# A change to a kernel

A Trainium2 kernel in Tile. Each change is traced through the code before it is run; then its result is given, and at the end why.

## The inputs

From the reference program:

~~~python
D_MODEL = 1024
BATCH = 1
SEQ = 512
DEPTH = 2
N_A_LAYERS = DEPTH // 2
N_B_LAYERS = DEPTH - N_A_LAYERS
HEAD_DIM = 64
MIX_WIDTH = D_MODEL
MEM_HEADS = 4
MEM_WIDTH = MEM_HEADS * HEAD_DIM
MAIN_WIDTH = MIX_WIDTH - MEM_WIDTH
CHUNK = 128
A_GROUPS = 6
A_GROUP_DIM = MAIN_WIDTH // A_GROUPS
FOX_HEADS = MAIN_WIDTH // HEAD_DIM
Q_BLOCK = 128
N_MEM = 256
D_FF = -(-8 * D_MODEL // (3 * 256)) * 256
RMS_EPS = 1e-6
LN_EPS = 1e-5
FORGET_BIAS = 4.0
DEPTH_2 = 1
CHUNK_2 = 64
EPS = 1e-6
SWA_HEADS = 16
SWA_KV_HEADS = 2
SWA_HEAD_DIM = 64
SWA_GROUP = SWA_HEADS // SWA_KV_HEADS
SWA_WINDOW = 128
SWA_WIN_CHUNKS = SWA_WINDOW // CHUNK_2
SWA_BLOCK = 128
GLA_HEADS = 4
GLA_KEY_DIM = D_MODEL // 2
GLA_VAL_DIM = D_MODEL
GLA_DK = GLA_KEY_DIM // GLA_HEADS
GLA_DV = GLA_VAL_DIM // GLA_HEADS
GLA_GATE_RANK = 16
GLA_GATE_NORM = 16.0
MEM_HEAD_DIM = 64
MEM_WIDTH_2 = MEM_HEADS * MEM_HEAD_DIM
D_FF_2 = -(-(8 * D_MODEL) // (3 * 256)) * 256
IN_COLS = int(sum(IN_SIZES))
def setup_inputs(seed=0):
    out = dict(first_inputs(seed))
    for name, value in second_inputs(seed + 1).items():
        if name != "x":
            out[name + "_2"] = value
    return out
def setup_inputs(seed=0):
    import zlib
    import numpy as np
    out = dict(_drawn_inputs(seed))
    spreads = {}
    factors = {'ln_mem': 4.836,
     'ln_v_b': 5.597,
     'b_forget': 26.472,
     'norm_mix_w_2': 8.0,
     'b_gate_2': 8.0,
     'attn_sinks_2': 8.0,
     'gla_gate_b_2': 6.169,
     'gla_norm_w_2': 8.0,
     'norm_mem_q_w_2': 8.0,
     'norm_mem_kv_w_2': 8.0,
     'norm_ffn_w_2': 7.768,
     'norm_final_w_2': 8.067}
    for name, (base, spread) in spreads.items():
        noise = np.random.default_rng([zlib.crc32(name.encode()), seed]).standard_normal(out[name].shape)
        drawn = base * np.exp(spread * noise) if base else spread * noise
        out[name] = jnp.asarray(drawn.astype(out[name].dtype))
    for name, factor in factors.items():
        out[name] = (out[name] * factor).astype(out[name].dtype)
    return out
~~~

## The kernel

This version passes the check below. Parts that the changes do not touch are left out, as marked.

~~~python
from contextlib import ExitStack
import numpy as np
import concourse.bass as bass
import concourse.tile as tile
from concourse import mybir
from concourse._compat import with_exitstack
from concourse.masks import make_identity
F32 = mybir.dt.float32
F32R = mybir.dt.float32r
BF16 = mybir.dt.bfloat16
AF = mybir.ActivationFunctionType
ALU = mybir.AluOpType
AX = mybir.AxisListType
PSUM = bass.MemoryType.PSUM
D = 1024
S = 512
NMEM = 256
MAIN = 768
FF = 2816
KT = 8
FT = FF // 128
FH = FT // 2
RMS_EPS = 1e-6
LN_EPS = 1e-5
BIG = 2.0 ** 100
HALVES = ((0, 256), (256, 512))
LNEXP, EXPTANH = "natural_log_exp_and_others", "exp_and_others"
SILU, GELU = "silu_and_others", "gelu_apprx_tanh_and_others"
GAINS = ["mix_pre0", "mix_pre1", "mix_post0", "mix_post1", "ffn_pre0", "ffn_pre1", "ffn_post0",
         "ffn_post1", "mem0", "mem1", "shared", "mix2", "memq2", "memkv2", "ffn2", "final2"]
GC = {n: 8 * i for i, n in enumerate(GAINS)}
C_BGATE = 8 * len(GAINS)
C_BGLA = C_BGATE + 16
C_GNORM = C_BGLA + 4
NCOL = C_GNORM + 2
class Job:
    def __init__(self, key, ap, kw, nk, lo):
        self.key, self.ap, self.kw, self.nk, self.lo = key, ap, kw, nk, lo
        self.grouped = None
        self.raw = None
        self.parts = None
def drain(g):
    for _ in g:
        pass
def chain(*gs):
    for g in gs:
        yield from g
# ... lines 48 to 50 left out
        for _ in range(na):
# ... lines 52 to 56 left out
        for _ in range(nb):
# ... lines 58 to 63 left out
class Net:
    RAW = 4
    def __init__(self, ctx, tc, A):
        self.tc, self.nc, self.A = tc, tc.nc, A
        self.const = ctx.enter_context(tc.tile_pool(name="const", bufs=1))
        self.rawp = ctx.enter_context(tc.tile_pool(name="raw", bufs=self.RAW))
        self.tiny = ctx.enter_context(tc.tile_pool(name="tiny", bufs=3))
        self.big = ctx.enter_context(tc.tile_pool(name="big", bufs=88))
        self.psp = ctx.enter_context(tc.tile_pool(name="psum", bufs=8, space=PSUM))
        self.n = 0
        self.jobs = []
        self.ahead = 2
        self.act_set = None
        self.di = self.si = self.ui = 0
    def name(self, s):
        self.n += 1
        return f"{s}_{self.n}"
    def T(self, s="t", dt=F32):
        return self.big.tile([128, 512], dt, tag="t", name=self.name(s))
    def R(self, s="r"):
        return self.T(s, F32R)
    def P(self, s="p"):
        return self.psp.tile([128, 512], F32, tag="p", name=self.name(s))
    def Y(self, w, s="y", tag=None):
        return self.tiny.tile([128, w], F32, tag=tag or f"y{w}", name=self.name(s))
    def mm(self, out, lhsT, rhs, start, stop):
        self.nc.tensor.matmul(out=out, lhsT=lhsT, rhs=rhs, start=start, stop=stop)
    def mm3(self, out, wh, wl, ah, al, start, stop):
        self.mm(out, wh, ah, start, False)
        self.mm(out, wh, al, False, False)
        self.mm(out, wl, ah, False, stop)
    def tr(self, out, in_):
        self.nc.tensor.transpose(out, in_, self.ident)
    def act(self, out, in_, func=AF.Copy, **kw):
        self.nc.scalar.activation(out=out, in_=in_, func=func, **kw)
    def tt(self, out, in0, in1, op, eng=None):
        (eng or self.nc.vector).tensor_tensor(out=out, in0=in0, in1=in1, op=op)
    def add(self, out, a, b, eng=None):
        self.tt(out, a, b, ALU.add, eng)
    def mul(self, out, a, b, eng=None):
        self.tt(out, a, b, ALU.mult, eng)
    def sub(self, out, a, b, eng=None):
        self.tt(out, a, b, ALU.subtract, eng)
    def stt(self, out, in0, scalar, in1, op0, op1):
        self.nc.vector.scalar_tensor_tensor(out=out, in0=in0, scalar=scalar, in1=in1, op0=op0, op1=op1)
    def ts(self, out, in0, s1, s2=None, op0=ALU.mult, op1=None):
        if s2 is None:
            self.nc.vector.tensor_scalar(out=out, in0=in0, scalar1=s1, scalar2=None, op0=op0)
        else:
            self.nc.vector.tensor_scalar(out=out, in0=in0, scalar1=s1, scalar2=s2, op0=op0, op1=op1)
    def copy_r(self, out, in_):
        self.nc.sync.dma_start(out=out.bitcast(F32), in_=in_.bitcast(F32))
    def table(self, *names):
        if self.act_set not in names:
            self.act_set = names[0]
            self.nc.scalar.preload_act_table_set(names[0])
    def split(self, hi, lo, src, eng=None):
        self.act(hi, src)
        self.sub(lo, src, hi.bitcast(F32), eng)
    def split_new(self, src, s="s", eng=None):
        hi, lo = self.R(s + "h"), self.R(s + "l")
        self.split(hi, lo, src, eng)
        return hi, lo
    def g(self, name, k):
        c = GC[name] + k
        return self.gains[:, c:c + 1]
    def job(self, key, ap, kw, nk, lo="v"):
        self.jobs.append(Job(key, ap, kw, nk, lo))
    def _dma(self):
        j = self.jobs[self.di]
        self.di += 1
        n = j.kw * j.nk
        j.raw = self.rawp.tile([128, 1024], F32, tag="raw", name=self.name("raw"))
        self.nc.sync.dma_start(out=j.raw[:, :n], in_=j.ap)
    def _split(self):
# ... lines 139 to 142 left out
        eng = self.nc.gpsimd if j.lo == "g" else None
# ... lines 144 to 151 left out
        j.raw = None
    def prefetch(self, splits):
        while self.si < min(len(self.jobs), splits):
            while self.di < min(len(self.jobs), self.si + self.RAW):
                self._dma()
            self._split()
        while self.di < min(len(self.jobs), self.si + self.RAW):
            self._dma()
    def use(self, key):
        j = self.jobs[self.ui]
        assert j.key == key, (j.key, key)
        self.ui += 1
        n = min(self.ui + self.ahead, len(self.jobs))
        while n < len(self.jobs) and self.jobs[n - 1].grouped and self.jobs[n].grouped == self.jobs[n - 1].grouped:
            n += 1
        self.prefetch(n)
        parts, j.parts = j.parts, None
        return parts
    def proj(self, outs, a, evac, toks=((0, S),), step=2, order=None):
        ws = []
        for keys in outs:
            w = []
            for key in keys:
                w += self.use(key)
            ws.append(w)
        order = order or list(range(len(a)))
        cnt = 0
        for t0, t1 in toks:
            pss = [self.P("pj") for _ in ws]
            for k in order:
                ah, al = a[k]
                for i, w in enumerate(ws):
                    self.mm3(pss[i][:, t0:t1], w[k][0], w[k][1], ah[:, t0:t1], al[:, t0:t1],
                             k == order[0], k == order[-1])
                    cnt += 1
                    if cnt % step == 0:
                        yield
            for i in range(len(ws)):
                evac(i, pss[i], t0, t1)
            yield "end"
    def rchain(self, acc_list, t0, t1, r):
        self.rchain_end(self.rchain_start(acc_list, t0, t1, r))
    def rchain_start(self, acc_list, t0, t1, r):
        return self.rchain_act(self.rchain_sum(acc_list, t0, t1), r)
    def rchain_sum(self, acc_list, t0, t1):
        ps = self.P("ss")
        c = slice(t0, t1)
        n = len(acc_list)
        for i, a in enumerate(acc_list):
            self.mm(ps[:, c], self.ones, a, i == 0, i == n - 1)
        return ps, c
    def rchain_act(self, state, r):
        ps, c = state
        v, l = self.T("v"), self.T("l")
        self.table(LNEXP)
        self.act(l[:, c], ps[:, c], AF.Ln, scale=1.0 / D, bias=self.eps6)
        self.act(l[:, c], l[:, c], AF.Exp, scale=-0.5)
        self.act(v[:, c], ps[:, c], AF.Identity, scale=1.0 / D, bias=self.eps6)
        return v, l, r, c
    def rchain_end(self, state):
        v, l, r, c = state
        t = self.T("t")
        self.stt(t[:, c], l[:, c], -0.5, l[:, c], ALU.mult, ALU.mult)
        self.mul(t[:, c], t[:, c], v[:, c])
        self.stt(r[:, c], t[:, c], 1.5, l[:, c], ALU.add, ALU.mult)
    def rtok(self, r, out, n=4):
        ps = self.P("rt")
        for i in range(n):
            self.tr(ps[:, i * 128:(i + 1) * 128], r[:, i * 128:(i + 1) * 128])
        self.nc.vector.tensor_copy(out=out.rearrange("p (n o) -> p n o", o=1),
                                   in_=ps.rearrange("p (n c) -> p n c", c=128)[:, :n, 0:1])
    def small_rsqrt(self, out, v, w):
        l, t = self.Y(w), self.Y(w)
        self.table(LNEXP)
        self.act(l, v, AF.Ln)
        self.act(l, l, AF.Exp, scale=-0.5)
        self.stt(t, l, -0.5, l, ALU.mult, ALU.mult)
        self.mul(t, t, v)
        self.stt(out, t, 1.5, l, ALU.add, ALU.mult)
    def pre_split(self, k, gname, hl, c):
        hi, lo = hl
        self.act(hi[:, c], self.h[k][:, c], scale=self.g(gname, k))
        self.stt(lo[:, c], self.h[k][:, c], self.g(gname, k), hi[:, c].bitcast(F32), ALU.mult, ALU.subtract)
    def sq_acc(self, acc, src, c, first, eng=None):
        if first:
            self.act(acc[:, c], src, AF.Square)
        else:
            t = self.T("sq")
            self.act(t[:, c], src, AF.Square)
            self.add(acc[:, c], acc[:, c], t[:, c], eng or self.nc.gpsimd)
    def new_a(self, n=KT):
        return [(self.R("ah"), self.R("al")) for _ in range(n)]
    def setup(self):
        nc, c = self.nc, self.const
        self.gains = c.tile([128, NCOL], F32, name="gains")
        nc.sync.dma_start(out=self.gains, in_=self.A["cols"])
        self.ident = c.tile([128, 128], F32, name="ident")
        make_identity(nc, self.ident)
        self.ones = c.tile([128, 128], F32, name="ones")
        nc.vector.memset(self.ones, 1.0)
        self.eps6 = c.tile([128, 1], F32, name="eps6")
        nc.vector.memset(self.eps6, RMS_EPS)
        self.identb = c.tile([128, 128], BF16, name="identb")
        nc.vector.tensor_copy(out=self.identb, in_=self.ident)
        self.maskb = c.tile([128, 128], BF16, name="maskb")
        m = self.T("mask")
        nc.vector.memset(m[:, :128], 0.0)
        nc.gpsimd.affine_select(out=m[:, :128], in_=m[:, :128], pattern=[[-1, 128]], compare_op=ALU.is_ge,
                                fill=-BIG, base=0, channel_multiplier=1)
        nc.vector.tensor_copy(out=self.maskb, in_=m[:, :128])
        self.halfb = c.tile([128, 18], F32, name="halfb")
    def late_setup(self):
        self.ts(self.halfb[:, :16], self.gains[:, C_BGATE:C_BGATE + 16], 0.5)
        self.ts(self.halfb[:, 16:18], self.gains[:, C_GNORM:C_GNORM + 2], 0.5)
    def build_jobs(self):
        A = self.A
        def stat(key, name, n0, n1, nk=KT, lo="v", base=None):
            base = n0 if base is None else base
            for n in range(n0, n1):
                self.job((key, n - base, 0), A[name][n][:, :nk * 128], 128, nk, lo)
        def mov(key, name, w, per, lo="v"):
            for k0 in range(0, KT, per):
                self.job((key, k0), A[name][:, k0 * w:(k0 + per) * w], w, per, lo)
        def ffn(key, g, u, d):
            for half in range(2):
                for i in range(half * FH, half * FH + FH):
                    stat((key, "g", i), g, i, i + 1)
                    if i == 1:
                        group(3)
                    stat((key, "u", i), u, i, i + 1)
                    if i == 1:
                        group(4)
                for n in range(KT):
                    k0 = half * FH
                    for ci, m in enumerate((8, 3)):
                        self.job((key, "d", half, n, ci), A[d][n][:, k0 * 128:(k0 + m) * 128], 128, m)
                        k0 += m
                if half == 1:
                    group(4)
        def group(n):
            for j in self.jobs[-n:]:
                j.grouped = len(self.jobs)
        stat("mk0", "w_mk0", 0, 2)
        mov("mv0", "w_mv0", 256, 4)
        stat("qm0", "w_in_a", 12, 14)
        mov("va", "w_va", 384, 2)
# ... lines 298 to 327 left out
        stat("qa0", "w_in2", 0, 4)
        stat("qa1", "w_in2", 4, 8)
        for n in range(8):
            stat(("gb", n), "w_in2", 42 + n, 43 + n, lo="g")
            stat(("go", n), "w_go", n, n + 1, lo="g")
        for n in range(8):
            stat(("ga", n), "w_in2", 34 + n, 35 + n)
            stat(("ao", n), "w_ao", n, n + 1)
        stat("mo", "w_mo", 0, 3)
        group(3)
        stat("mo", "w_mo", 3, 8, base=0)
        stat("mq2", "w_mq2", 0, 2)
        stat("mk2", "w_mk2", 0, 2)
        mov("mv2", "w_mv2", 256, 4)
        stat("mmo", "w_mmo", 0, 8, nk=2)
        group(8)
        ffn("f2", "w_g2", "w_u2", "w_d2")
    def mem_load(self, name):
        ts = []
        for i in range(4):
            t = self.T("mem")
            self.nc.sync.dma_start(out=t, in_=self.A[name][:, i * 512:(i + 1) * 512])
            ts.append(t)
        return ts
    def mem_norm(self, mem):
        acc = self.T("macc")
        for i in range(4):
            self.sq_acc(acc, mem[i], slice(0, 512), i == 0, self.nc.vector)
        r = self.T("rmem")
        rt = self.const.tile([128, 2], F32, name=self.name("rmt"))
        done = []
        def get(tok):
            if not done:
                self.rchain([acc[:, 0:256], acc[:, 256:512]], 0, 256, r)
                done.append(0)
            if tok and len(done) == 1:
                self.rtok(r, rt, 2)
                done.append(1)
            return rt if tok else r
        return get
    def mem_split(self, mem, gname):
        a = []
        for i in range(4):
            hi, lo = self.R("mh"), self.R("ml")
            for e in range(2):
                c = slice(e * 256, (e + 1) * 256)
                g = self.g(gname, 2 * i + e)
                self.act(hi[:, c], mem[i][:, c], scale=g)
                self.stt(lo[:, c], mem[i][:, c], g, hi[:, c].bitcast(F32), ALU.mult, ALU.subtract)
                a.append((hi[:, c], lo[:, c]))
        return a
    def mem_k(self, key, a, r, out):
        def evac(i, ps, t0, t1):
            x = self.T("mkx")
            self.mul(x[:, :256], ps[:, :256], r(False)[:, :256])
            kh, kl = self.R("KH"), self.R("KL")
            for e in range(2):
                c = slice(e * 256, e * 256 + 256)
                self.k_stack(kh[:, c], kl[:, c], x[:, :256], e)
                out.append((kh[:, c], kl[:, c]))
        yield from self.proj([[(key, i, 0)] for i in range(2)], a, evac, toks=((0, 256),))
    def k_stack(self, kh, kl, x, e):
        s = slice(e * 64, e * 64 + 64)
        o = slice(64 - e * 64, 128 - e * 64)
        self.act(kh[s], x[s])
        self.copy_r(kh[o], kh[s])
        self.sub(kl[s], x[s], kh[s].bitcast(F32))
        self.copy_r(kl[o], kl[s])
    def q_stack(self, q, x, e):
        s = slice(e * 64, e * 64 + 64)
        o = slice(64 - e * 64, 128 - e * 64)
        self.act(q[s], x[s])
        self.sub(q[o], x[s], q[s].bitcast(F32))
    def mem_v(self, key, a, r, out):
        pss = [self.P("mv") for _ in range(2)]
        for k0 in (0, 4):
            w = self.use((key, k0))
            for i in range(4):
                k = k0 + i
                for tt in range(2):
                    c = slice(tt * 128, tt * 128 + 128)
                    ah, al = a[k]
                    wh, wl = w[i]
                    self.mm3(pss[tt][:, :256], ah[:, c], al[:, c], wh, wl, k == 0, k == 7)
                if i % 2:
                    yield
        for tt in range(2):
            v = self.R("mvc")
            self.v_stack(v.rearrange("p (h c) -> p h c", c=128), pss[tt][:, :256], r(True)[:, tt:tt + 1])
            out.append(v)
        yield
    def v_stack(self, out, ps, r):
        p = ps.rearrange("p (h c) -> p h c", c=64)
        self.act(out[:, :, 0:64], p, scale=r)
        self.stt(out[:, :, 64:128], p, r, out[:, :, 0:64].bitcast(F32), ALU.mult, ALU.subtract)
    def pv_evac(self, ps, dst, e):
        t = self.T("pvt")
        self.act(t[0:64], ps[64:128])
        self.add(dst[e * 64:e * 64 + 64], ps[0:64], t[0:64])
    def mem_attn(self, q, K, V, dst):
        st = {}
        def stage_a(h):
            self.table(LNEXP, EXPTANH)
            kh, kl = K[h]
            nm, sm = self.Y(4, tag="nm"), self.Y(4, tag="sm")
            pt = []
            for b in range(2):
                ps = self.P("mq")
                for i in range(2):
                    c = slice((2 * b + i) * 128, (2 * b + i + 1) * 128)
                    o = ps[:, i * 256:(i + 1) * 256]
                    self.mm(o, q[h][:, c], kh, True, False)
                    self.mm(o, q[h][:, c], kl, False, True)
                self.nc.vector.tensor_reduce(out=nm[:, 2 * b:2 * b + 2], in_=ps.rearrange("p (i k) -> p i k", k=256),
                                             axis=AX.X, op=ALU.max, negate=True)
                p = self.T("mp")
                for i in range(2):
# ... lines 445 to 449 left out
        def stage_n(h):
            pt, sm = st[h]
            rc = self.Y(4, tag="rc")
            self.nc.vector.reciprocal(out=rc, in_=sm)
            for j in range(4):
                p = pt[j // 2][:, (j % 2) * 256:(j % 2) * 256 + 256]
                self.ts(p, p, rc[:, j:j + 1])
        def stage_b(h):
            pt, _ = st[h]
            r = []
            for s in range(2):
                ps = self.P("mt")
                for j in range(4):
                    self.tr(ps[:, j * 128:(j + 1) * 128],
                            pt[j // 2][:, (j % 2) * 256 + s * 128:(j % 2) * 256 + s * 128 + 128])
                r.append(self.split_new(ps, "pT"))
            st[h] = r
        def stage_c(h):
            r = st.pop(h)
            ps = self.P("mo")
            for s in range(2):
                v = V[s][:, h * 128:(h + 1) * 128]
                self.mm(ps, v, r[s][0], s == 0, False)
                self.mm(ps, v, r[s][1], False, s == 1)
            self.pv_evac(ps, dst[h // 2], h % 2)
# ... lines 475 to 478 left out
            if 0 <= n - 1 < 4:
                stage_b(n - 1)
                yield
            if n < 4:
                stage_n(n)
            if 0 <= n - 2 < 4:
                stage_c(n - 2)
                yield
    def mproj(self, key, w, per, a, evac):
        pss = [self.P("mp") for _ in range(4)]
        for k0 in range(0, KT, per):
            ws = self.use((key, k0))
            for i in range(per):
                k = k0 + i
                ah, al = a[k]
                wh, wl = ws[i]
                for tt in range(4):
                    c = slice(tt * 128, tt * 128 + 128)
                    self.mm3(pss[tt][:, :w], ah[:, c], al[:, c], wh, wl, k == 0, k == KT - 1)
                    if tt % 2:
                        yield
        for tt in range(4):
            evac(tt, pss[tt])
        yield
    def out_post(self, groups, a, part, gpost, gnext, order=None, lead=4):
        y = [None] * KT
        acc = self.T("yacc")
        last_sq = {}
        r = self.T("rpost")
        def evac(j, ps, t0, t1):
            c = slice(t0, t1)
            if y[j] is None:
                y[j] = self.T("y")
            if part is None:
                self.act(y[j][:, c], ps[:, c])
                src = ps[:, c]
            else:
                self.add(y[j][:, c], ps[:, c], part[j][:, c])
                src = y[j][:, c]
            if j == KT - 1:
                last_sq[t0] = self.T("sqy")
                self.act(last_sq[t0][:, c], src, AF.Square)
            else:
                self.sq_acc(acc, src, c, j == 0, self.nc.vector if j == KT - 2 else None)
        j0 = 0
        for grp in groups[:-1]:
            yield from self.proj(grp, a, lambda i, ps, t0, t1, j0=j0: evac(j0 + i, ps, t0, t1), order=order)
            j0 += len(grp)
        late = []
        def evac_last(i, ps, t0, t1):
            if t0 == 0:
                evac(j0 + i, ps, t0, t1)
            else:
                late.append((j0 + i, ps, t0, t1))
        gen = self.proj(groups[-1], a, evac_last, toks=HALVES, order=order)
        for v in gen:
            yield
            if v == "end":
                break
        for _ in range(lead):
            next(gen)
            yield
        c = HALVES[0]
        self.rchain([x[:, c[0]:c[1]] for x in (acc, last_sq[0])], *c, r)
        yield from gen
        self.a = self.new_a()
        self.acc = self.T("hacc")
        self._post = (y, acc, last_sq, r, gpost, gnext)
        self.post_half(0, 0, 4)
        for args in late:
            evac(*args)
    def post_half(self, half, k0, k1):
        y, acc, last_sq, r, gpost, gnext = self._post
        c = slice(*HALVES[half])
        for k in range(k0, k1 + 1):
            if k < k1:
                t = self.T("pt")
                self.stt(t[:, c], y[k][:, c], self.g(gpost, k), r[:, c], ALU.mult, ALU.mult)
                self.add(self.h[k][:, c], self.h[k][:, c], t[:, c], self.nc.gpsimd if k in (1, 4, 6) else None)
            if k > k0:
                self.pre_split(k - 1, gnext, self.a[k - 1], c)
                self.sq_acc(self.acc, self.h[k - 1][:, c], c, k == 1)
    def with_post(self, gen, n=4):
        ahead, self.ahead = self.ahead, 0 if n < 12 else self.ahead
        for i, v in enumerate(gen):
            if i == n:
                y, acc, last_sq, r, gpost, gnext = self._post
                c = HALVES[1]
                st = self.rchain_sum([x[:, c[0]:c[1]] for x in (acc, last_sq[c[0]])], *c)
                self.post_half(0, 4, 6)
                st = self.rchain_act(st, r)
                self.post_half(0, 6, KT)
                self.rchain_end(st)
                self.post_half(1, 0, KT)
                self._post = None
                self.ahead = ahead
                self.prefetch(self.ui + ahead)
            yield v
    def lazy_r(self, acc):
        r = self.T("rpre")
        done = []
        def get(t0, t1):
            if not any(d0 <= t0 and t1 <= d1 for d0, d1 in done) and sum(d1 - d0 for d0, d1 in done) < S:
                done.append((t0, t1))
                self.rchain([acc[:, t0:t1]], t0, t1, r)
            return r
        return get
    def ffn_body(self, key, a, rget, first, halves, part_add=None):
        part = [None] * KT
        for half in range(2):
            hid = [None] * FH
            gate, up = {}, {}
            def ev(kind, i, ps, t0, t1):
                r = rget(t0, t1)
                c = slice(t0, t1)
                if kind == "g":
                    if i not in gate:
                        gate[i] = self.T("gate")
                    x = gate[i]
                    self.mul(x[:, c], ps[:, c], r[:, c])
                    if t1 == S:
                        self.table(SILU)
                        self.act(x, x, AF.Silu)
                else:
                    if i not in up:
                        up[i] = self.T("up")
                    u = up[i]
                    self.mul(u[:, c], ps[:, c], r[:, c])
                    if t1 == S:
                        self.mul(u, u, gate.pop(i), self.nc.gpsimd)
                        hid[i - half * FH] = self.split_new(up.pop(i), "h")
            todo = [(kind, i) for i in range(half * FH, half * FH + FH) for kind in "gu"]
            grps = []
            if half == 0:
                grps.append(todo[:first])
                todo = todo[first:]
            grps += [[x] for x in todo]
            for gi, grp in enumerate(grps):
                toks = HALVES if half == 0 and gi == 0 and halves else ((0, S),)
                yield from self.proj([[((key, k, i), 0, 0)] for k, i in grp], a,
                                     lambda q, ps, t0, t1, grp=grp: ev(*grp[q], ps, t0, t1), toks=toks)
            if half == 1:
                self.table(LNEXP)
                self.hid, self.part = hid, part
                return
            def evd(n, ps):
                part[n] = self.T("part")
                if part_add is None:
                    self.act(part[n], ps)
                else:
                    self.add(part[n], ps, part_add[n])
            for n in range(KT):
                yield from self.proj([self.down_keys(key, 0, n)], hid, lambda i, ps, t0, t1, n=n: evd(n, ps))
    def down_keys(self, key, half, n):
        return [(key, "d", half, n, c) for c in range(2)]
    def out_groups(self, key):
        return [[[(key, n, 0)] for n in g] for g in ([0, 1, 2], [3], [4], [5], [6, 7])]
    def down_groups(self, key):
        return [[self.down_keys(key, 1, n) for n in g] for g in ([0], [1], [2], [3], [4], [5], [6, 7])]
    def in_order(self, gen):
        with self.tc.manual_schedule(engines={mybir.EngineType.PE}):
            drain(gen)
    def ffn(self, key, gpost, gnext, pre=()):
        body = self.ffn_body(key, self.a, self.lazy_r(self.acc), 3, True)
        drain(self.with_post(chain(pre, body), 12 if pre else 4))
        self.a = None
        hid, part = self.hid, self.part
        self.hid = self.part = None
        drain(self.out_post(self.down_groups(key), hid, part, gpost, gnext))
    def layer0(self):
        nc, A = self.nc, self.A
        mem = self.mem_load("memT")
        self.prefetch(0)
        self.h = []
        for k in range(KT):
            t = self.T("h")
            nc.sync.dma_start(out=t, in_=A["xT"][k])
            self.h.append(t)
        am = self.mem_split(mem, "mem0")
        K0, V0 = [], []
        rm = []
        gen = self.mem_k("mk0", am, lambda tok: rm[0](tok), K0)
        next(gen)
        rm = [self.mem_norm(mem)]
        next(gen)
        a = self.new_a()
        acc = self.T("hacc")
        for k in range(KT):
            self.pre_split(k, "mix_pre0", a[k], slice(0, S))
            self.sq_acc(acc, self.h[k], slice(0, S), k == 0)
            if k % 2:
                next(gen)
        drain(gen)
        rm = rm[0]
        rget = self.lazy_r(acc)
        drain(self.mem_v("mv0", am, rm, V0))
        Q = []
        def evac_q(i, ps, t0, t1):
            x = self.T("qx")
            self.stt(x, ps, 0.125, rget(0, S), ALU.mult, ALU.mult)
            for e in range(2):
                q = self.R("qs")
                self.q_stack(q, x, e)
                Q.append(q)
        gen = self.proj([[("qm0", i, 0)] for i in range(2)], a, evac_q)
        next(gen)
        lnw, bsp, wsp = {}, [], []
        for i in range(2):
            for nm in ("ln_v_g", "ln_v_b"):
                t = self.T("lnv")
                nc.sync.dma_start(out=t[:, :384], in_=A[nm][:, i * 384:(i + 1) * 384].partition_broadcast(128))
                lnw[nm, i] = t[:, :384]
            t = self.T("bsp")
            nc.sync.dma_start(out=t[:, :384], in_=A["b_sp"][:, i * 384:(i + 1) * 384].partition_broadcast(128))
            bsp.append(t)
            t = self.T("wsp")
            nc.sync.dma_start(out=t[:, :384], in_=A["w_sp"][:, i * 384:(i + 1) * 384])
            t3 = t[:, :384].rearrange("p (g t) -> p g t", t=128)
            nc.gpsimd.affine_select(out=t3, in_=t3, pattern=[[0, 3], [1, 128]], compare_op=ALU.is_ge, fill=0.0,
                                    base=0, channel_multiplier=-1)
            wsp.append(t)
        drain(gen)
        r = rget(0, S)
        rt = self.const.tile([128, 4], F32, name="rt0")
        vg = [[self.T("vg") for _ in range(2)] for _ in range(4)]
        def evac_v(i):
            def f(tt, ps):
                if i == 0 and tt == 0:
                    self.rtok(r, rt)
                self.table(GELU)
                self.act(vg[tt][i][:, :384], ps[:, :384], AF.Gelu_apprx_tanh, scale=rt[:, tt:tt + 1])
            return f
        mixm = [self.T("mixm") for _ in range(2)]
        vgen = chain(self.mproj("va", 384, 2, a, evac_v(0)), self.mproj("vb", 384, 2, a, evac_v(1)))
        for _ in range(5):
            next(vgen)
        drain(weave(vgen, self.mem_attn(Q, K0, V0, mixm), 2, 1))
        ws = []
        for i in range(2):
# ... lines 718 to 720 left out
        mv = self.const.tile([128, 4, 2], F32, name="mv")
        rs = self.const.tile([128, 4], F32, name="lnrs")
        vn = [[None] * 2 for _ in range(4)]
        def ln_stats():
            for tt in range(4):
                s = self.tiny.tile([128, 2, 6], F32, tag="bst", name=self.name("bst"))
                for i in range(2):
                    nc.vector.bn_stats(out=s[:, i, :], in_=vg[tt][i][:, :384])
                nc.vector.bn_aggr(out=mv[:, tt, :], in_=s)
            vv = self.Y(4, tag="lnvv")
            self.ts(vv.rearrange("p (t o) -> p t o", o=1), mv[:, :, 1:2], LN_EPS, op0=ALU.add)
            self.small_rsqrt(rs, vv, 4)
        def ln_apply(tt):
            for i in range(2):
                v = vg[tt][i][:, :384]
                self.ts(v, v, mv[:, tt, 0:1], rs[:, tt:tt + 1], ALU.subtract, ALU.mult)
                self.mul(v, v, lnw["ln_v_g", i])
                self.add(v, v, lnw["ln_v_b", i], nc.gpsimd)
            for i in range(2):
                hi, lo = self.R("vnh"), self.R("vnl")
                self.split(hi[:, :384], lo[:, :384], vg[tt][i][:, :384])
                vn[tt][i] = (hi, lo)
        mix = [None] * KT
        u = [None] * 6
        def evac_u(n, ps):
            u[n] = self.T("u")
            self.mul(u[n], ps, r)
            self.table(GELU)
            self.act(u[n], u[n], AF.Gelu_apprx_tanh)
        def spatial(g):
            ps = self.P("sp")
            i, o = g // 3, (g % 3) * 128
            wh, wl = (w[:, o:o + 128] for w in ws[i])
            for c in range(4):
                vh, vl = (v[:, o:o + 128] for v in vn[c][i])
                self.mm3(ps[:, c * 128:(c + 1) * 128], vh, vl, wh, wl, True, True)
            sp = self.T("sp")
            b = bsp[i][:, o:o + 128].rearrange("p (o t) -> p o t", o=1).to_broadcast([128, 4, 128])
            self.add(sp.rearrange("p (c t) -> p c t", t=128), ps.rearrange("p (c t) -> p c t", t=128), b)
            self.mul(sp, sp, u[g], nc.gpsimd if g < 5 else None)
            mix[g] = self.split_new(sp, "mix")
        def gating():
            ln_stats()
            yield
            for tt in range(4):
                ln_apply(tt)
                yield
            for i in range(2):
                mix[6 + i] = self.split_new(mixm[i], "mix")
                yield
            for g in range(6):
                spatial(g)
                yield
        ug = chain(*[self.proj([[("u", n, 0)]], a, lambda i, ps, t0, t1, n=n: evac_u(n, ps)) for n in range(6)])
        drain(weave(ug, gating(), 3, 1))
        return mix, mem, rm
    def fox_logf(self, f):
        nc = self.nc
        z = f.rearrange("p t h -> p (t h)")
        e, u, l = (self.Y(48) for _ in range(3))
        self.table(LNEXP)
        self.act(e, z, AF.Abs)
        self.act(e, e, AF.Exp, scale=-1.0)
# ... lines 784 to 790 left out
        cc = self.const.tile([128, 2, 512], F32R, name="cc")
# ... lines 792 to 795 left out
        one, c = self.T("one"), self.T("c")
        nc.vector.memset(one[0:12], 1.0)
        nc.vector.tensor_tensor_scan(out=c[0:12], data0=one[0:12], data1=ps[0:12], initial=0.0,
                                     op0=ALU.mult, op1=ALU.add)
        self.split(cc[0:12, 0, :], cc[0:12, 1, :], c[0:12])
    def layer1(self, K1, V1):
        nc, A = self.nc, self.A
# ... lines 803 to 806 left out
        Q = []
        def ev(kind, n, ps, t0, t1):
            r = rget(t0, t1)
            c = slice(t0, t1)
            if kind == "qm1":
                if n not in xm:
                    xm[n] = self.T("qmx")
                x = xm[n]
            else:
                if q[n] is None:
                    q[n] = self.T("q")
                x = q[n]
# ... lines 819 to 825 left out
        g0 = self.proj([[(k, n, 0)] for k, n in first], a,
                       lambda i, ps, t0, t1: ev(*first[i], ps, t0, t1), toks=HALVES)
        drain(self.with_post(g0))
        rest = chain(*[self.proj([[("q1", n, 0)]], a, lambda i, ps, t0, t1, n=n: ev("q1", n, ps, t0, t1))
                       for n in range(1, 6)])
        def ssplit(s):
            for k in range(KT):
                self.pre_split(k, "shared", s[k], slice(0, S))
                yield
        mixm = [self.T("mixm") for _ in range(2)]
        for _ in range(9):
# ... lines 837 to 840 left out
        for _ in range(3):
# ... lines 842 to 846 left out
        rt = self.const.tile([128, 4], F32, name="rt1")
        self.rtok(r, rt)
        V = [[self.R("fv") for _ in range(3)] for _ in range(4)]
        f = self.const.tile([128, 4, 12], F32, name="fz")
        bf = self.const.tile([128, 12], F32, name="bf")
        nc.sync.dma_start(out=bf, in_=A["b_forget"].partition_broadcast(128))
        def vev(tt, ps, h0, p0, n):
            while n:
                slot, o = h0 // 4, h0 % 4
                m = min(n, 4 - o)
                self.v_stack(V[tt][slot].rearrange("p (h c) -> p h c", c=128)[:, o:o + m, :],
                             ps[:, p0:p0 + m * 64], rt[:, tt:tt + 1])
                h0, p0, n = h0 + m, p0 + m * 64, n - m
        def evb(tt, ps):
            self.stt(f[:, tt, :], ps[:, 384:396], rt[:, tt:tt + 1], bf, ALU.mult, ALU.add)
            vev(tt, ps, 6, 0, 6)
        q2 = [self.R("q2") for _ in range(4)]
        k2 = [self.R("k2") for _ in range(4)]
        def aug_init():
            for i in range(4):
                rows = slice(64 - (i % 2) * 64, 128 - (i % 2) * 64)
                for t, row, val in ((q2[i], 32, -1.0), (k2[i], 0, 1.0)):
                    z = self.T("z")
                    nc.gpsimd.memset(z[rows], 0.0)
                    nc.gpsimd.memset(z[rows][row:row + 2], val)
                    self.act(t[rows], z[rows])
                    yield
# ... lines 874 to 879 left out
        HALF = ((A0, B0), (B0, A0))
        qst = {}
        def qprep(n):
            b = (2 * n) % 4
            qs, ql = [self.R("qs") for _ in range(2)], self.R("ql")
            for e, (rows, other) in enumerate(HALF):
                self.act(qs[e][rows], q[n][rows])
                self.sub(ql[rows], q[n][rows], qs[e][rows].bitcast(F32), nc.gpsimd)
                self.copy_r(q2[b + e][rows], qs[e][rows])
                self.copy_r(qs[e][other], ql[rows])
                self.copy_r(q2[b + e][other][0:2], cc[0][2 * n + e:2 * n + e + 1])
            qst[n] = qs
        def kproj(n):
            def evac(i, ps, t0, t1):
                b = (2 * n) % 4
                x = self.T("kx")
                self.mul(x, ps, r)
                kh = [self.R("kh") for _ in range(2)]
                for e, (rows, other) in enumerate(HALF):
                    self.act(kh[e][rows], x[rows])
                    self.act(kh[e][other], x[rows])
                    self.sub(k2[b + e][rows], x[rows], kh[e][rows].bitcast(F32))
                    self.copy_r(k2[b + e][other][32:34], cc[0][2 * n + e:2 * n + e + 1])
                stacks[n] = kh
            yield from self.proj([[("fk", n, 0)]], s, evac)
        st = {}
        LOC = {0: (0, 0), 2: (0, 128), 1: (1, 0), 3: (2, 0)}
        TLOC = {0: (0, 0), 3: (1, 0), 1: (1, 128), 2: (2, 0)}
# ... lines 908 to 929 left out
        def stage_n(h):
            pt, sm = st[h]
            rc = self.Y(4, tag="rc")
            nc.vector.reciprocal(out=rc, in_=sm)
            for i in range(4):
                bk, o = LOC[i]
                p = pt[bk][:, o:o + (i + 1) * 128]
                self.ts(p, p, rc[:, i:i + 1])
# ... lines 938 to 1001 left out
    def layer2(self):
        nc, A = self.nc, self.A
# ... lines 1004 to 1006 left out
        def evk(n, ps, t0, t1):
            c = slice(t0, t1)
            if kx[n] is None:
                kx[n] = self.T("kx")
            self.mul(kx[n][:, c], ps[:, c], rget(t0, t1)[:, c])
# ... lines 1012 to 1015 left out
        rt = self.const.tile([128, 4], F32, name="rt2")
# ... lines 1017 to 1022 left out
        alr = self.const.tile([128, 4, 16], F32, name="alr")
        def put(tt, c0, p0, n, ps):
            while n:
                sl, o = divmod(c0, 512)
                m = min(n, 512 - o)
                hi, lo = v[tt][sl]
                self.act(hi[:, o:o + m], ps[:, p0:p0 + m], scale=rt[:, tt:tt + 1])
                self.stt(lo[:, o:o + m], ps[:, p0:p0 + m], rt[:, tt:tt + 1], hi[:, o:o + m].bitcast(F32),
                         ALU.mult, ALU.subtract)
                c0, p0, n = c0 + m, p0 + m, n - m
        def vce(tt):
            return vc[tt // 2][:, (tt % 2) * 256:(tt % 2) * 256 + 256]
        def vco(tt):
            return vo[tt // 2][:, (tt % 2) * 256:(tt % 2) * 256 + 256]
        def evc(tt, ps):
            self.ts(alr[:, tt, :], ps[:, 384:400], rt[:, tt:tt + 1])
            put(tt, 768, 0, 256, ps)
            self.v_stack(vce(tt).rearrange("p (h c) -> p h c", c=128), ps[:, 256:384], rt[:, tt:tt + 1])
# ... lines 1041 to 1045 left out
        aend = self.const.tile([128, 4, 8], F32, name="aend")
# ... lines 1047 to 1097 left out
        def transposes():
            for tt in range(4):
                ps = self.P("kt")
                for g in range(4):
                    self.tr(ps[:, g * 128:(g + 1) * 128], kx[g][:, tt * 128:(tt + 1) * 128])
                kd[tt] = self.split_new(ps, "kd")
                yield
        gen = chain(self.mproj("gva", 384, 2, a, lambda tt, ps: put(tt, 0, 0, 384, ps)),
                    self.mproj("gvb", 384, 2, a, lambda tt, ps: put(tt, 384, 0, 384, ps)))
        for _ in range(5):
# ... lines 1108 to 1110 left out
        def evq(n, ps):
            x = self.T("gqx")
            self.stt(x, ps, 128.0 ** -0.5, r, ALU.mult, ALU.mult)
            qc[n] = []
            for i in range(2):
                qq = self.R("qc")
                q4 = qq.rearrange("p (c e t) -> p c e t", e=2, t=64)
                x3 = x[:, i * 256:(i + 1) * 256].rearrange("p (c t) -> p c t", t=64)
                self.act(q4[:, :, 0, :], x3)
                self.sub(q4[:, :, 1, :], x3, q4[:, :, 0, :].bitcast(F32))
                qc[n].append(qq)
        gq = chain(*[self.proj([[("gq", n, 0)]], a, lambda i, ps, t0, t1, n=n: evq(n, ps)) for n in range(4)])
        for _ in range(3):
# ... lines 1124 to 1126 left out
        def evg(n, ps):
            gx, th = self.T("gx"), self.T("th")
            self.mul(gx, ps, r)
            self.table(EXPTANH)
            self.act(th, gx, AF.Tanh, scale=0.5)
            self.stt(gx, th, 1.0, gx, ALU.add, ALU.mult)
            sil[n] = gx
# ... lines 1134 to 1175 left out
        def gla():
            for c in range(9):
                if c < 8:
                    gla_kv(c)
                    yield
                if c:
                    gla_o(c - 1)
                    yield
        ogT = [None] * 8
        def gla_norm():
            ss = self.const.tile([128, 4, 4], F32, name="gss")
            rs = self.const.tile([128, 16], F32, name="grs")
# ... lines 1188 to 1211 left out
        KA = []
        def evka(i, ps, t0, t1):
            x = self.T("kax")
            self.mul(x, ps, r)
            for e in range(2):
                kh, kl = self.R("KH"), self.R("KL")
                self.k_stack(kh, kl, x, e)
                KA.append((kh, kl))
# ... lines 1220 to 1234 left out
        gen = chain(gg, self.proj([[("ka", 0, 0)]], a, evka),
                    *[self.proj([[("qa0", n, 0)]], a, lambda i, ps, t0, t1, n=n: evqa(n, ps)) for n in range(4)])
        drain(weave(gen, chain(gla(), gla_norm()), 2, 1))
        sink = self.const.tile([128, 8], F32, name="sink")
        nsink = self.const.tile([128, 8], F32, name="nsink")
# ... lines 1240 to 1244 left out
        def width(c):
            return (c + 1 - max(0, c - 2)) * 64
# ... lines 1247 to 1276 left out
        def sw_n(u):
            w = width(u % 8)
            pt, sm, sk = st[u]
            self.add(sm, sm, sk)
            rc = self.Y(4, tag="rc")
            nc.vector.reciprocal(out=rc, in_=sm)
            for j in range(4):
                p = pt[j // 2][:, (j % 2) * 256:(j % 2) * 256 + w]
                self.ts(p, p, rc[:, j:j + 1])
        def sw_parts(c):
            if c < 2:
                return [(width(c), 0, vce(0))]
            if c % 2 == 0:
                return [(128, 0, vce((c - 2) // 2)), (64, 128, vce(c // 2))]
            return [(128, 0, vco((c - 3) // 2)), (64, 128, vco((c - 1) // 2))]
# ... lines 1292 to 1342 left out
        def ev_gate(c, n, ps):
            t = self.T("gt")
            self.mul(t, ps, r)
            self.table(EXPTANH)
            self.act(t, t, AF.Tanh, scale=0.5, bias=self.halfb[:, c:c + 1])
            th[n] = t
        def ev_go(n, ps):
            mg[n] = th.pop(n)
            self.stt(mg[n], mg[n], 1.0, ps, ALU.add, ALU.mult)
        def ev_ao(n, ps):
            t = th.pop(n)
            self.stt(t, t, 1.0, ps, ALU.add, ALU.mult)
            self.add(t, t, mg[n], nc.gpsimd)
            mgs[n] = self.split_new(t, "mg")
        def filler():
            for n in range(4):
                yield from self.proj([[("qa1", n, 0)]], a, lambda i, ps, t0, t1: evqa(4 + n, ps))
            for n in range(8):
                yield from self.proj([[(("gb", n), 0, 0)]], a, lambda i, ps, t0, t1: ev_gate(8 + n, n, ps))
                yield from self.proj([[(("go", n), 0, 0)]], ogT, lambda i, ps, t0, t1: ev_go(n, ps))
        self.ahead = 1
        fill = filler()
        for _ in range(6):
# ... lines 1366 to 1371 left out
        mem = self.mem_load("mem2T")
        nxt = self.new_a()
        acc = self.T("hacc")
        def ev_res(j, ps, scale, gname, nxt, acc):
            if scale is None:
                self.add(self.h[j], ps, self.h[j])
            else:
                self.stt(self.h[j], ps, scale, self.h[j], ALU.mult, ALU.add)
            self.pre_split(j, gname, nxt[j], slice(0, S))
            self.sq_acc(acc, self.h[j], slice(0, S), j == 0, nc.vector if j >= 6 else None)
# ... lines 1382 to 1390 left out
        def evq2(i, ps, t0, t1):
            x = self.T("qx")
            self.stt(x, ps, 0.125, rq, ALU.mult, ALU.mult)
            for e in range(2):
                q = self.R("qs")
                self.q_stack(q, x, e)
                Q.append(q)
        gen = self.proj([[("mq2", i, 0)] for i in range(2)], nxt, evq2)
        for _ in range(3):
# ... lines 1400 to 1407 left out
        self.acc = self.T("hacc")
# ... lines 1409 to 1413 left out
        acc = self.T("facc")
# ... lines 1415 to 1417 left out
        def evac(j, ps, t0, t1):
            c = slice(t0, t1)
            if xf[j] is None:
                xf[j] = self.T("xf")
            self.add(xf[j][:, c], ps[:, c], self.part[j][:, c])
            if j == KT - 1:
                sql[t0] = self.T("sqf")
                self.act(sql[t0][:, c], xf[j][:, c], AF.Square)
            else:
                self.sq_acc(acc, xf[j][:, c], c, j == 0, nc.vector if j == KT - 2 else None)
        def fin(t0, t1):
            c = slice(t0, t1)
            self.rchain([acc[:, c], sql[t0][:, c]], t0, t1, r)
            for k in range(KT):
                o = self.T("o")
                self.stt(o[:, c], xf[k][:, c], self.g("final2", k), r[:, c], ALU.mult, ALU.mult)
                nc.sync.dma_start(out=self.A["out"][k][:, c], in_=o[:, c])
        j0 = 0
        groups = self.down_groups("f2")
# ... lines 1437 to 1439 left out
        gen = self.proj(groups[-1], self.hid, lambda i, ps, t0, t1: evac(j0 + i, ps, t0, t1), toks=HALVES)
# ... lines 1441 to 1443 left out
        for _ in range(4):
# ... lines 1445 to 1451 left out
        mix, mem, rm = self.layer0()
        self.late_setup()
        order = [6, 7, 0, 1, 2, 3, 4, 5]
        gen = self.out_post(self.out_groups("wo0"), mix, None, "mix_post0", "ffn_pre0", order=order)
        for _ in range(14):
            next(gen)
        am = self.mem_split(mem, "mem1")
# ... lines 1459 to 1461 left out
        pre = chain(self.mem_k("mk1", am, rm, K1), self.mem_v("mv1", am, rm, V1))
        self.ffn("f0", "ffn_post0", "mix_pre1", pre)
        mix, tail = self.layer1(K1, V1)
        gen = self.out_post(self.out_groups("wo1"), mix, None, "mix_post1", "ffn_pre1", order=order)
        for _ in tail:
# ... lines 1467 to 1472 left out
def _stat(w):
    K, N = w.shape
    n = N // 128
    return np.ascontiguousarray(w.reshape(K // 128, 128, n, 128).transpose(2, 1, 0, 3).reshape(n, 128, K))
def _mov(w):
    K, N = w.shape
    return np.ascontiguousarray(w.reshape(K // 128, 128, N).transpose(1, 0, 2).reshape(128, -1))
def _pack(i):
    i = {k: np.asarray(v) for k, v in i.items()}
    P = {}
# ... lines 1483 to 1519 left out
def net(ctx, tc, A):
    n = Net(ctx, tc, A)
    with tc.manual_schedule(engines={mybir.EngineType.Activation, mybir.EngineType.SP}):
        n.run()
def kernel(**inputs):
    import concourse.bacc as bacc
    from concourse.bass_utils import run_bass_kernel_spmd
    P = _pack(inputs)
    nc = bacc.Bacc("TRN2", target_bir_lowering=False, num_devices=1)
    A = {k: nc.dram_tensor(k, a.shape, mybir.dt.from_np(a.dtype), kind="ExternalInput").ap() for k, a in P.items()}
    A["out"] = nc.dram_tensor("out", (KT, 128, S), F32, kind="ExternalOutput").ap()
    with tile.TileContext(nc) as tc:
        net(tc, A)
    r = run_bass_kernel_spmd(nc, [P], core_ids=[0])
    o = np.asarray(r.results[0]["out"]).reshape(D, S)
    return np.ascontiguousarray(o.T).reshape(1, S, D)
~~~

## The check

Each version is built for the chip and then run in the instruction-level simulator with its race detector on. The run must end, and the outputs must be finite and agree with the reference within bounds. A version can fail by a data race, a semaphore race, a deadlock, NaN or inf, wrong values, a read of memory that it has not written, or a refusal by the build. The simulator fills memory that was never written with NaN and refuses most reads of bytes that still belong to an earlier tile. Tile gives a tile its slot at its first write; tiles of one tag take their slots in the order in which the code first writes them, while other ready work may be reordered; a deadlock over slots is found when the kernel is built.

## Change 1, to the kernel above

~~~diff
--- before.py
+++ after.py
@@ -558,7 +558,7 @@
             if k > k0:
                 self.pre_split(k - 1, gnext, self.a[k - 1], c)
                 self.sq_acc(self.acc, self.h[k - 1][:, c], c, k == 1)
-    def with_post(self, gen, n=4):
+    def with_post(self, gen, n=6):
         ahead, self.ahead = self.ahead, 0 if n < 12 else self.ahead
         for i, v in enumerate(gen):
             if i == n:
@@ -640,7 +640,7 @@
             drain(gen)
     def ffn(self, key, gpost, gnext, pre=()):
         body = self.ffn_body(key, self.a, self.lazy_r(self.acc), 3, True)
-        drain(self.with_post(chain(pre, body), 12 if pre else 4))
+        drain(self.with_post(chain(pre, body), 12 if pre else 6))
         self.a = None
         hid, part = self.hid, self.part
         self.hid = self.part = None
~~~

### Trace

1. The diff, hunk by hunk.
- Hunk 1: `with_post` default `n` goes 4 → 6. It moves the point where the second-half post block is traced (`rchain_sum`, `post_half(0, 4, 6)`, `post_half(0, 6, KT)`, `post_half(1, 0, KT)`). That block writes `self.h[k]`, `self.a[k]` (tag "t"), `self.acc`, `r` and one PSUM tile "ss" (tag "p"). The printed user of the default is `drain(self.with_post(g0))` in `layer1`.
- Hunk 2: `ffn` without `pre` passes 6 instead of 4. With `pre` it stays 12.

2. What is written before `with_post` starts. `out_post` ends with `self.a = self.new_a()` and `self.post_half(0, 0, 4)`. That loop runs k = 0..4, and `if k > k0: self.pre_split(k - 1, gnext, self.a[k - 1], c)` writes a[0..3], columns 0:256 only. a[4..7] receive their first write in `with_post`, through `post_half(0, 4, 6)` (a[4], a[5]) and `post_half(0, 6, KT)` (a[6], a[7]). `self.acc[:, 0:256]` holds squares of k = 0..3 until then.

3. When the block fires. In `for i, v in enumerate(gen): if i == n:` the value with index n is fetched first, so n+1 yields of `gen` have been traced before the block. In `proj`, `cnt` counts `mm3` calls and `if cnt % step == 0: yield` with step 2. The yield with index i therefore follows mm3 number 2(i+1).

4. The FFN body. `ffn_body(key, self.a, self.lazy_r(self.acc), 3, True)` has first = 3, so the first group is `todo[:3]`, three outputs, with `toks = HALVES`. `order` is 0..7. For columns 0:256, each k costs 3 mm3: mm3 number m (from 1) has k = (m−1)//3 and output (m−1)%3.
- k=0: m 1–3; k=1: 4–6; k=2: 7–9; k=3: 10–12; k=4: 13–15; k=7: 22–24.
- Old n=4: the block fires after m=10, which is k=3. Only a[0..3] have been read, all written by step 2.
- n=5 would fire after m=12, the last mm3 of k=3.
- New n=6: the block fires after m=14. m=13 and m=14 are k=4, outputs 0 and 1.

5. Does anything write a[4][:, 0:256] before m=13? The read is `self.mm3(pss[i][:, t0:t1], w[k][0], w[k][1], ah[:, t0:t1], al[:, t0:t1], ...)` with `ah, al = a[4]`. These are the tiles from `new_a()`, `self.R("ah"), self.R("al")`. Their first writer is `pre_split(4, ...)`, reached in `post_half(0, 4, 6)` at k=5, which is traced after m=14. Tile derives dependencies from traced order, so the six matmuls of m=13 and m=14 precede the write and the write is ordered behind them. They read a tile that has had no write and, since a slot is given at first write, no contents of its own.

6. Is that path reached? `self.ffn("f0", "ffn_post0", "mix_pre1", pre)` passes `pre`, a `chain` generator object, which is truthy, so n = 12 as before. `self.ahead` is set by `0 if n < 12 else self.ahead`, and 4 and 6 both give 0. The calls for the later FFNs lie in the left-out lines of `run`, so hunk 2 is not shown to be reached by a printed call.

7. The default in `layer1`. `g0 = self.proj([[(k, n, 0)] for k, n in first], a, ..., toks=HALVES)` then `drain(self.with_post(g0))`. The definition of `first` is left out. `rest` covers `("q1", n)` for n in `range(1, 6)` and `ev` handles "qm1" tiles, so q1 tile 0 and the qm1 tiles remain for `first`; `mixm` has two tiles and memory width 256 gives two. That makes three outputs and the same arithmetic as step 4: m=13, 14 read a[4] early. For a general width w, the first read of k=4 is m = 4w+1. It falls at or before 14 for w ≤ 3, so any width up to 3 fails. `_post` here comes from the `out_post` that closes `ffn("f0")`, which again wrote only a[0..3].

8. Remaining effects. `rget(0, 256)` reads `self.acc` in the evacuation after m=24, still after the block at m=14, so the sum over all eight k is complete. PSUM tiles live at the block are the three "pj" tiles, "ss" and the late evacuations, the same set at n=4 and n=6. No new operand, engine or semaphore appears.

9. Weighing. One fault stands: matmuls read a[4][:, 0:256] before `pre_split(4, ...)` writes it, on every schedule, first in `layer1`'s `g0`. The access is a read of a tile never written, whose bytes are unassigned or belong to an earlier "t" tile. A builder objection to a tile read before its first write is possible but not shown in printed lines; NaN or wrong values would come only after the read. The forecast is a read of unwritten memory.

Verdict before the run: it reads memory that it has not written, or goes out of bounds (chance of passing: 3 in 100).

### Result

The version read memory that it had not written, or went out of bounds.

~~~text
RuntimeError: Attempt to read data for sbuf tensor ah_1071_5069 (id: 952) accessed memory that's potentially conflicting with
  - sqy_1056_4979 (line 82, id: 940)
~~~

## Trying a fix

Steps 4, 5 and 7 found it. Counting names from `sqy_1056` (two "pj", "ss", "v", "l", "t", then `new_a`) makes `ah_1071` the hi tile of a[4], read while unwritten; `sqy_1056` last held the bytes. `out_post` has to write a[4]'s first half.

~~~diff
--- before.py
+++ after.py
@@ -545,5 +545,5 @@
         self.acc = self.T("hacc")
         self._post = (y, acc, last_sq, r, gpost, gnext)
-        self.post_half(0, 0, 4)
+        self.post_half(0, 0, 5)
         for args in late:
             evac(*args)
@@ -566,5 +566,5 @@
                 c = HALVES[1]
                 st = self.rchain_sum([x[:, c[0]:c[1]] for x in (acc, last_sq[c[0]])], *c)
-                self.post_half(0, 4, 6)
+                self.post_half(0, 5, 6)
                 st = self.rchain_act(st, r)
                 self.post_half(0, 6, KT)
~~~

`post_half(0, 0, 5)` runs `pre_split(4, ...)` at k=5, before `with_post` draws a value; `post_half(0, 5, 6)` still updates `h[5]` and splits a[5]. The old n=4 passed at m=10, so a default-n stationary group has at least three outputs, and m=14 stops at k=4. The a[4] pair and a few temporaries take slots before the late evacuations; their inputs do not depend on those, so a slot deadlock is unlikely. Calls in left-out lines are the remaining risk. Chance of passing: 90 in 100.

The patched version passed the check.

The run confirms that writing a[4]'s first half in `out_post` is enough for the build and the simulator; the patched version was not run on a chip. The patch cures the fault and keeps n=6. It gives up the old place of k=4, whose update and split are now traced before the late evacuations. For three outputs call 14 is two calls before k=5's first read at call 16. Hunk 2 was not tested alone.

## Why change 1 failed

The rule comes from the code: every tile half that a consumer reads must have its write traced before that read. `proj` yields every second `mm3`, so, where no other generator runs before the group, 2(n+1) calls are traced before the block in `with_post`. With j tiles split beforehand and w outputs in the group, and where no other generator runs before the group as `pre` does for "f0", that count must not exceed j·w.

Before the change j was 4 and n was 4: 10 calls against 12 for three outputs, and that distance protected the lines.

A chip would be harmed too (not run): outputs 0 and 1 would accumulate stale bytes in place of the k=4 term in columns 0:256.

The trace in hindsight. Steps 3 to 5 decided it and hold: 14 `mm3` calls precede the block at n=6, and k=4 begins at call 13 for three outputs.

Step 7 inferred the width of `first`, whose definition is left out, and step 9's "first in `layer1`'s `g0`" rests on that inference. The message identifies a[4] but not the caller. Step 6 correctly left the later `ffn` calls unseen.

The result settles the doubt in step 9: the build accepted the read before the first write, and the simulator refused it, because the bytes belonged to an earlier "t" tile. The patched version left both yield counts at 6 and moved the write instead.

To carry over. When a change moves the yield count at which a producer block is woven into a matmul generator, convert yields to `mm3` calls and find the first k read whose tile only that block writes. Here, where no other generator runs before the group as `pre` does for "f0", 2(n+1) must not exceed the number of tiles written beforehand times the number of outputs in the group.
